# A change to a kernel

A Trainium2 kernel in raw Bass. Each change is traced through the code before it is run; then its result is given, and at the end why.

## The inputs

From the reference program:

~~~python
D_MODEL = 1024
BATCH = 1
SEQ = 2048
DEPTH = 1
DEC_BATCH = 1
DEC_SEQ = 64
PAST_LEN = 1024
CHUNK = 64
N_BRANCH = 4
W_BR = D_MODEL // 2
GMLP_CHUNK = 128
GMLP_HEADS = 4
GMLP_HD = W_BR // GMLP_HEADS
CONV_K = 31
POOL_WINDOWS = (2, 4, 8, 16)
POOL_GROUPS = len(POOL_WINDOWS)
POOL_GD = W_BR // POOL_GROUPS
POOL_STATE = max(POOL_WINDOWS) - 1
SHORT_K = 3
N_PARTS = 12
N_IN = N_PARTS * W_BR + N_BRANCH * D_MODEL
SPLITS = tuple(W_BR * i for i in range(1, N_PARTS + 1))
EPS = 1e-6
kernel_name = 'hybrid_gated_branch_streaming_step'
_drawn_inputs = setup_inputs
def setup_inputs(seed: int = 0) -> dict:
    key = jax.random.key(seed)
    ks = jax.random.split(key, 22)
    n = jax.random.normal
    f32 = jnp.float32
    return {
        'x_prompt': n(ks[0], (BATCH, SEQ, D_MODEL), f32),
        'x_sample': n(ks[1], (DEC_BATCH, DEC_SEQ, D_MODEL), f32),
        'state_conformer_conv': 0.5 * n(ks[2], (DEPTH, DEC_BATCH, CONV_K - 1, W_BR), f32),
        'state_pool': n(ks[3], (DEPTH, DEC_BATCH, POOL_STATE, W_BR), f32),
        'state_short_conv': 0.5 * n(ks[4], (DEPTH, DEC_BATCH, SHORT_K - 1, W_BR), f32),
        'g_pre': 1.0 + 0.05 * n(ks[5], (DEPTH, D_MODEL), f32),
        'g_post': 1.0 + 0.05 * n(ks[6], (DEPTH, D_MODEL), f32),
        'w_in': n(ks[7], (DEPTH, D_MODEL, N_IN), f32) * D_MODEL ** -0.5,
        'b_gate': 0.02 * n(ks[8], (DEPTH, N_BRANCH * D_MODEL), f32),
        'ln_v_g': 1.0 + 0.05 * n(ks[9], (DEPTH, W_BR), f32),
        'ln_v_b': 0.02 * n(ks[10], (DEPTH, W_BR), f32),
        'w_s': n(ks[11], (DEPTH, GMLP_HEADS, GMLP_CHUNK, GMLP_CHUNK), f32) * GMLP_CHUNK ** -0.5,
        'b_s': 1.0 + 0.1 * n(ks[12], (DEPTH, GMLP_HEADS, GMLP_CHUNK), f32),
        'conv_b_w': n(ks[13], (DEPTH, CONV_K, W_BR), f32) * CONV_K ** -0.5,
        'conv_b_bias': 0.02 * n(ks[14], (DEPTH, W_BR), f32),
        'ln_b_g': 1.0 + 0.05 * n(ks[15], (DEPTH, W_BR), f32),
        'ln_b_b': 0.02 * n(ks[16], (DEPTH, W_BR), f32),
        'pool_w': n(ks[17], (DEPTH, POOL_GROUPS, POOL_GD, POOL_GD), f32) * POOL_GD ** -0.5,
        'pool_scale': 1.0 + 0.1 * n(ks[18], (DEPTH, W_BR), f32),
        'conv_d_w': n(ks[19], (DEPTH, SHORT_K, W_BR), f32) * SHORT_K ** -0.5,
        'w_branch': n(ks[20], (DEPTH, N_BRANCH, W_BR, D_MODEL), f32) * W_BR ** -0.5,
        'w_out': n(ks[21], (DEPTH, D_MODEL, D_MODEL), f32) * D_MODEL ** -0.5,
    }
def setup_inputs(seed=0):
    import zlib
    import numpy as np
    out = dict(_drawn_inputs(seed))
    spreads = {}
    factors = {'state_short_conv': 8.768,
     'b_gate': 8.0,
     'ln_v_b': 2.725,
     'conv_b_bias': 6.788,
     'ln_b_g': 3.954,
     'ln_b_b': 23.286,
     'state_pool': 3.302,
     'pool_scale': 3.015,
     'b_s': 3.374}
    for name, (base, spread) in spreads.items():
        noise = np.random.default_rng([zlib.crc32(name.encode()), seed]).standard_normal(out[name].shape)
        drawn = base * np.exp(spread * noise) if base else spread * noise
        out[name] = __import__('jax').numpy.asarray(drawn.astype(out[name].dtype))
    for name, factor in factors.items():
        out[name] = (out[name] * factor).astype(out[name].dtype)
    return out
~~~

## The kernel

This version passes the check below. Parts that the changes do not touch are left out, as marked.

~~~python
import concourse.bass as bass
from concourse import mybir
F32 = mybir.dt.float32
F32R = mybir.dt.float32r
ALU = mybir.AluOpType
ACT = mybir.ActivationFunctionType
P = 128
DM = 1024
WB = 512
SEQ = 2048
DEC = 64
KT = DM // P
CT = WB // P
CK = 31
CH = CK - 1
PH = 15
SH = 2
EPS = 1e-6
BLK = 512
NBLK = SEQ // BLK
# ... lines 21 to 28 stand in the diff
    UNIT0[_n], MAIN0[_n] = _u, _m
    _u += _c
    _m += _c // 2 if _n[0] == "G" else _c
UPB, MAIN = _u, _m
NU = UPB * NBLK
A_U, A_V, A_Z, B_A, B_B, B_Z, C_X, C_Z, D_B, D_C, D_X, D_Z = range(12)
BRANCHES = [2, 0, 3, 1]
OUTBUF = [0, 1, 0, 1]
COLS = {}
# ... lines 38 to 44 stand in the diff
def half_unit(u):
    r = u % UPB
    return any(n[0] == "G" and UNIT0[n] <= r < UNIT0[n] + c and (r - UNIT0[n]) % 2 for n, c in SECTIONS)
def unit_tiles(u):
    return CT if half_unit(u) else KT
def side_jobs():
# ... lines 51 to 56 stand in the diff
                        ("H", 0 if last else 2)]:
            first[name, j + (name == "H")] = k
# ... lines 59 to 61 left out
SIDE = side_jobs()
def build(nc, x_t, w_main, w_branch, cols, rows, bs_rows, ws_t, mask_t, pool_w, ident_in,
# ... lines 64 to 66 left out
    def sb(name, shape, dt=F32, addr=None):
        n = 4
        for s in shape[1:]:
            n *= s
        if addr is None:
            addr = at[0]
            at[0] += (n + 31) // 32 * 32
        return nc.alloc_sbuf_tensor_at(name, list(shape), dt, offset=addr).ap()
    at[0] = (nc.sbuf_base + 31) // 32 * 32
    h_hi, h_lo = sb("h_hi", [P, KT, WMAX], F32R), sb("h_lo", [P, KT, WMAX], F32R)
# ... lines 77 to 83 left out
    cb = sb("cb", [P, CT, WMAX])
# ... lines 85 to 87 left out
    EL = PH + BLK + PH + DEC + 2
# ... lines 89 to 91 left out
    vT = sb("vT", [P, CT, WMAX], addr=a)
    a += CT * WMAX * 4
    win_a = sb("win_a", [P, EL], addr=a)
    pooled = [sb(f"pooled{b}", [P, WMAX], addr=a + EL * 4 + b * WMAX * 4) for b in range(2)]
    a = at[0]
    xr = sb("xr", [P, KT, WMAX])
    cpy = [sb(f"cpy{b}", [P, WMAX], addr=a + b * WMAX * 4) for b in range(2)]
# ... lines 99 to 104 stand in the diff
    sq_y = sb("sq_y", [P, WMAX], addr=a + EL * 4)
    tmp = sb("tmp", [P, WMAX])
    diag = sb("diag", [P, BLK // P + 1, P])
    ones = sb("ones", [P, P])
    mean_dm = sb("mean_dm", [P, 2])
    lnv_g_bc, lnv_b_bc = sb("lnv_g_bc", [P, WB]), sb("lnv_b_bc", [P, WB])
    bs_bc = sb("bs_bc", [P, CT, P])
    ws = sb("ws", [P, CT, P])
    poolw = sb("poolw", [P, CT, P])
    ident = sb("ident", [P, P])
    mean_mat = sb("mean_mat", [P, P])
# ... lines 116 to 124 left out
    acc = nc.alloc_psum_tensor("acc", [P, 2, 2, 512], F32).ap()
    side = nc.alloc_psum_tensor("side", [P, 2, 1024], F32).ap()
# ... lines 127 to 132 left out
    acc_free = [sem(f"acc_free{s}") for s in range(2)]
    side_done, side_free = sem("side_done"), sem("side_free")
    z_sig_ready, sig_used = sem("z_sig_ready"), sem("sig_used")
    cpy_used, ext_used = sem("cpy_used"), sem("ext_used")
    vn_ready, pooled_ready, sums_ready = sem("vn_ready"), sem("pooled_ready"), sem("sums_ready")
# ... lines 138 to 145 left out
    states_ready, states_stored, v_stored = sem("states_ready"), sem("states_stored"), sem("v_stored")
# ... lines 147 to 154 left out
    def accv(s, j):
        if j == NBLK - 1:
            return acc[:, s, :, 0:WMAX // 2]
        return acc[:, s, 0, :]
    def tv(ap, j):
        if j == NBLK - 1:
            return ap[:, 0:WMAX].rearrange("p (a b) -> p a b", a=2)
        return ap[:, 0:BLK]
# ... lines 163 to 167 left out
        for t0, n, c0 in segments(j, hist):
# ... lines 169 to 173 left out
    def side_pieces(j):
        return [(0, BLK), (BLK, DEC)] if j == NBLK - 1 else [(0, BLK)]
    def c1(name, i=0):
        return col[:, bass.ds(COLS[name] + i, 1)]
    def f(ap):
        return ap.bitcast(F32)
    TPB = BLK // P
# ... lines 181 to 183 left out
    def load_x(eng, j):
        for b in range(KT // 2):
            eng.dma_start(xr[:, 2 * b:2 * b + 2, 0:width(j)],
                          x_t[:, 2 * b:2 * b + 2, j * BLK:j * BLK + width(j)]).then_inc(x_loaded[b], 16)
    def each(eng, start, end, body):
        if end - start == 1:
            body(start)
        else:
            with eng.Fori(start, end) as i:
                body(i)
# ... lines 194 to 196 left out
    def _(sp):
        def load(u, r, src, n):
            if not isinstance(u, int) or u >= RING:
                sp.wait_ge(w_lo_done, u - RING + 1)
            sp.dma_start(w_raw[r % RING][:, 0:n], src).then_inc(w_landed[r % RING], 16)
        load_x(sp, 0)
        for b in range(KT // 2 - 1):
            sp.wait_ge(x_loaded[b], 16)
        for j in range(NBLK):
# ... lines 206 to 212 stand in the diff
                            if r % 2 == 0:
# ... lines 214 to 220 stand in the diff
                    def body(i):
                        for r in range(4):
                            src = w_main[bass.ds(MAIN0[name] + i * 4 + r, 1), :, :].rearrange("o p n -> (o p) n")
                            load(u0 + i * 4 + r, r, src, DM)
# ... lines 225 to 230 left out
    def _(pool):
        def lo(u, r, n, first=False):
# ... lines 233 to 236 left out
        def tick(u, r, like):
            if not isinstance(u, int) or u + AHEAD < NU:
                lo(u + AHEAD, r + AHEAD, unit_tiles(like + AHEAD) * P)
        powers = [0]
        def power(n, rows=P):
            powers[0] += 1
            pool.wait_ge(msq_ready, powers[0])
            pool.tensor_tensor(rstd[0:rows, 0:n], msq[0:rows, 0:n], nhalf[0:rows, 0:n],
                               ALU.pow).then_inc(rstd_ready, 1)
# ... lines 246 to 262 left out
        for j in range(NBLK):
            last = j == NBLK - 1
            for name, count in SECTIONS:
                u0 = j * UPB + UNIT0[name]
                def body(i, like=0):
# ... lines 268 to 295 stand in the diff
            pool.wait_ge(y_scaled, m // 2 + 1)
            pool.tensor_tensor(xr[:, m, :], xr[:, m, :], yT[:, m, :], ALU.add).then_inc(y_odd_ready, 1)
    @blk.scalar
    def _(act):
        def hi(u, r, n, first=False):
            s = r % RING
            act.wait_ge(w_landed[s], (u // RING + 1) * 16 if isinstance(u, int) else u)
            act.activation(w_hi[s][:, 0:n], w_raw[s][:, 0:n], ACT.Copy).then_inc(w_hi_done, 1)
        def tick(u, r, like):
            if isinstance(u, int) and u + AHEAD >= NU:
                return
            s = (r + AHEAD) % RING
            n = unit_tiles(like + AHEAD) * P
            if not isinstance(u, int) or u >= 1:
                act.wait_ge(acc_done, u)
            act.wait_ge(w_landed[s], (u - r) * (16 // RING) + ((r + AHEAD) // RING + 1) * 16)
            act.activation(w_hi[s][:, 0:n], w_raw[s][:, 0:n], ACT.Copy).then_inc(w_hi_done, 1)
        def done(u):
            act.wait_ge(acc_done, u + 1)
        def sigmoid(j, u, r, q, par, ready, bias=0.0):
            done(u)
# ... lines 317 to 322 stand in the diff
            a, b = Y_GROUPS[g]
            act.wait_ge(y_ready, j * KT + b)
            act.dma_start(y_t[:, a:b, j * BLK:j * BLK + width(j)], xr[:, a:b, 0:width(j)]).then_inc(y_stored, 16)
        def h_part(j, k):
            act.wait_ge(xs_ready, j * KT + k + 1)
            w = width(j)
            act.activation(h_hi[:, k, 0:w], xr[:, k, 0:w], ACT.Copy).then_inc(h_hi_done, 1)
        for dst, src in [(ident[:, :], ident_in), (col[:, :], cols)]:
# ... lines 331 to 338 left out
        for dst, src in [(bs_bc[:, :, :], bs_rows.partition_broadcast(P)),
                         (ws[:, :, :], ws_t), (tmp[:, 0:P], mask_t), (poolw[:, :, :], pool_w),
                         (smp_g[:, :, :], st_conv), (smp_c[:, :, :], st_pool), (smp_d[:, :, :], st_short),
                         (lnv_g_bc[:, :], rows[0:WB].partition_broadcast(P)),
                         (lnv_b_bc[:, :], rows[WB:2 * WB].partition_broadcast(P))]:
# ... lines 344 to 349 left out
        for j in range(NBLK):
# ... lines 351 to 371 left out
            u0 = ub + UNIT0["C"]
            for r in range(8):
# ... lines 374 to 376 left out
                if r % 4 < 2:
# ... lines 378 to 380 left out
                    pcs = pieces(j, PH)
                    for n, (t0, m, c0, b, a0) in enumerate(pcs):
# ... lines 383 to 389 stand in the diff
                c = r // 2
                tick(u, r, u)
                if r % 2 == 0:
                    done(u)
                    if j * 8 + c >= 2:
# ... lines 395 to 416 stand in the diff
                    u = u0 + i * 4 + r
                    tick(u, r, u0 + like * 4 + r)
                    if r == 0:
                        done(u)
# ... lines 421 to 442 stand in the diff
                tick(u, r, u)
                done(u)
                act.wait_ge(sig_used, q0 + 56 + r - 1)
                act.activation(tv(sig[r % 2], j), accv(r % 2, j), ACT.Square).then_inc(sq_ready, 1)
                act.activation(tv(yT[:, r, :], j), accv(r % 2, j), ACT.Copy,
                               scale=c1("g_post", r)).then_inc(acc_free[r % 2], 1)
# ... lines 449 to 460 left out
        for dst, src in [(conv_p, halo_g), (pool_p, halo_c), (short_p, halo_d),
                         (conv_s, smp_g), (pool_s, smp_c), (short_s, smp_d)]:
# ... lines 463 to 466 left out
    def _(dve):
# ... lines 468 to 495 left out
        def ready_at(s, half):
            dve.wait_ge(acc_free[s], half + 1)
# ... lines 498 to 507 left out
        def conv_step(j, t):
            dve.drain()
            for c in range(CT):
                for t0, n, c0 in segments(j, CH):
                    src = glu[:, c, bass.ds(c0 - CH + t, n)]
                    dst = cb[:, c, t0:t0 + n]
                    if isinstance(t, int) and t == 0:
                        dve.tensor_scalar(dst, src, c1("conv_w", c * CK), c1("conv_bias", c), ALU.mult, ALU.add)
                    else:
                        dve.scalar_tensor_tensor(dst, src, c1("conv_w", c * CK + t), dst, ALU.mult, ALU.add)
# ... lines 518 to 537 left out
        dve.drain().then_inc(side_free, 1)
        dve.wait_ge(const_loaded, 16 * 9)
        dve.tensor_tensor(ws[:, :, :], ws[:, :, :], tmp[:, 0:P].unsqueeze(1).to_broadcast([P, CT, P]), ALU.mult)
        dve.wait_ge(halo_zeroed, 1)
        dve.drain().then_inc(const_ready, 1)
        for j in range(NBLK):
            last = j == NBLK - 1
            ub = j * UPB
            w = width(j)
            dve.wait_ge(acc_done, ub + 2)
# ... lines 548 to 551 left out
            for c in range(CT):
# ... lines 553 to 555 left out
                for t0, m, c0, b, a0 in pieces(j, CH):
                    ins = dve.tensor_tensor(glu[:, c, c0:c0 + m], acc[:, 1, b, a0:a0 + m],
# ... lines 558 to 560 left out
                if j:
# ... lines 562 to 564 left out
                    else:
                        if c == 1:
                            dve.wait_ge(xres_loaded, 16 * j)
                            dve.wait_ge(side_done, k + 2)
                        for m in range(*Y_GROUPS[c - 1]):
                            y_chunk(j - 1, m, k + 1)
                        if c == 3:
                            dve.drain().then_inc(side_free, 1)
            dve.drain()
# ... lines 574 to 581 stand in the diff
                if t == TPB:
                    return side[0:DEC, (k + 2) % 2, 0:WB]
# ... lines 584 to 590 left out
            dve.tensor_scalar(msq[:, 0:TPB], mv[:, 0:TPB, 1], EPS, None, ALU.add).then_inc(msq_ready, 1)
# ... lines 592 to 594 left out
                dve.wait_ge(y_stored, 16 * len(Y_GROUPS) * j)
# ... lines 596 to 611 stand in the diff
                dve.drain()
                dve.bn_aggr(mv[0:DEC, TPB, :], stats[0:DEC, TPB, :])
                dve.drain()
                dve.tensor_scalar(msq[0:DEC, 0:1], mv[0:DEC, TPB, 1:2], EPS, None, ALU.add).then_inc(msq_ready, 1)
                msqs[0] += 1
# ... lines 617 to 623 stand in the diff
                length = BLK + PH + (PH + DEC if last else 0)
                ready_at(c % 2, (ub + UNIT0["C"]) // 2 + c // 2 * 2)
                src, bufs = e, [win_a, win_b]
                for s in range(c + 1):
# ... lines 628 to 632 left out
                    src = dst
# ... lines 634 to 650 left out
            for i in range(2):
# ... lines 652 to 656 left out
                    pool_chunk(c)
# ... lines 658 to 698 stand in the diff
                        half = i * 2 + (u0 // 2 + r)
                        ready_at(0, half)
                        dve.wait_ge(acc_done, i * 4 + (u0 + 2 * r + 2))
                        dst = merged[:, bass.ds(m, 1), 0:w].rearrange("p o w -> p (o w)")
                        if ph == 0:
                            dve.tensor_tensor(tv(dst, j), accv(1, j), tv(sig[r], j),
                                              ALU.mult).then_inc(acc_free[1], 1)
                            dve.drain().then_inc(sig_used, 1)
                        else:
                            dve.tensor_tensor(tv(tmp, j), accv(1, j), tv(sig[r], j),
                                              ALU.mult).then_inc(acc_free[1], 1)
                            dve.drain().then_inc(sig_used, 1)
                            dve.tensor_tensor(dst, dst, tmp[:, 0:w], ALU.add)
                            if ph == 3:
                                dve.drain()
                                split_merged(m)
                        if ph == 2 and not last:
                            if r == 0:
                                dve.wait_ge(x_loaded[i], 16 * (j + 2))
                            dve.drain()
                            dve.tensor_tensor(tmp[:, 0:wn], xr[:, m, 0:wn], xr[:, m, 0:wn], ALU.mult)
                            dve.drain()
                            add_square(sq_x, tmp, wn, m == 0)
# ... lines 722 to 729 stand in the diff
                    for i in range(start, end):
                        body(i)
                else:
                    each(dve, start, end, body)
            def split_merged(m):
                b, c = m // CT, m % CT
                src, hi, lo = merged[:, m, 0:w], merged_hi[b][:, c, 0:w], merged_lo[b][:, c, 0:w]
# ... lines 737 to 743 stand in the diff
                dve.tensor_copy(e[:, 0:SH], halo_d[:, i, :])
                if last:
                    dve.tensor_copy(e[:, SH + BLK:2 * SH + BLK], smp_d[:, i, :])
                half = u // 2 + 2 * i
                ready_at(0, half)
                dve.wait_ge(acc_done, u + 4 * i + 2)
                for t0, m, c0, b, a0 in pieces(j, SH):
                    ins = dve.tensor_tensor(e[:, c0:c0 + m], acc[:, 1, b, a0:a0 + m], cpy[par][:, t0:t0 + m],
# ... lines 752 to 754 left out
                for tap in range(3):
                    for t0, m, c0 in segments(j, SH):
                        src, dst = e[:, c0 - SH + tap:c0 - SH + tap + m], tmp[:, t0:t0 + m]
                        if tap == 0:
                            dve.tensor_scalar(dst, src, c1("short_w", i * 3), None, ALU.mult)
                        else:
                            dve.scalar_tensor_tensor(dst, src, c1("short_w", i * 3 + tap), dst, ALU.mult, ALU.add)
                    dve.drain()
# ... lines 763 to 805 stand in the diff
                                  ALU.mult).then_inc(ln_ready, 1)
            dve.drain().then_inc(side_free, 1)
            for c in range(CT):
                u = ub + UNIT0["Z"] + c
                dve.wait_ge(lnsig_ready, j * CT + c + 1)
                dve.tensor_scalar(cb[:, c, 0:w], cb[:, c, 0:w], c1("ln_g", c), c1("ln_b", c), ALU.mult, ALU.add)
                dve.drain()
# ... lines 813 to 825 stand in the diff
            if not last:
                rstd_rows(j + 1, SIDE["H", j + 1])
            merge(3, 1, 2)
            if not last:
                dve.wait_ge(side_done, SIDE["H", j + 1] + 2)
# ... lines 831 to 851 left out
    def _(pe):
        def run_unit(j, u, half, r, rhs_hi, rhs_lo, nk, per_k=None):
            s, slot = r % 2, r % RING
            if not isinstance(half, int) or half >= 1:
                pe.wait_ge(acc_free[s], half)
            pe.wait_ge(w_lo_done, u + 1)
            for k in range(nk):
                if per_k:
                    per_k(k)
                wk = slice(k * P, (k + 1) * P)
                for n, (wt, mv_) in enumerate([(w_hi, rhs_hi), (w_hi, rhs_lo), (w_lo, rhs_hi)]):
                    for b, (t0, m) in enumerate(tiles(j)):
                        ins = pe.matmul(acc[:, s, b, 0:m], wt[slot][:, wk], mv_[:, k, t0:t0 + m],
                                        start=(k == 0 and n == 0), stop=(k == nk - 1 and n == 2))
            ins.then_inc(acc_done, 1)
        def section(j, name, start, end, body):
            u0 = j * UPB + UNIT0[name]
            if j == 0 and name == "B":
                for i in range(start, end):
                    body(i, u0 + 4 * i, u0 // 2 + 2 * i)
            else:
                each(pe, start, end, lambda i: body(i, i * 4 + u0, i * 2 + u0 // 2))
        def full(j):
            return lambda i, u, half, r: run_unit(j, u + r, half + r // 2, r, h_hi, h_lo, KT)
        def slot_free(k):
            if not isinstance(k, int) or k >= 2:
                pe.wait_ge(side_free, k - 1)
        def sum_job(j, k, src, mean):
            slot_free(k)
            for t in range(n_tok(j)):
                n = rows_of(t)
                ins = pe.matmul(side[0:n, k % 2, t:t + 1], src[:, t * P:t * P + n], mean, start=True, stop=True)
            ins.then_inc(side_done, 1)
# ... lines 885 to 908 left out
        for j in range(NBLK):
            last = j == NBLK - 1
            w = width(j)
            ub = j * UPB
            for r in range(8):
# ... lines 914 to 918 left out
                if j and r == 3:
# ... lines 920 to 961 stand in the diff
                for t in range(n_tok(j)):
                    n = rows_of(t)
# ... lines 964 to 970 stand in the diff
                    for r in (0, 2):
                        run_unit(j, u + r, half + r // 2, r, h_hi, h_lo, KT)
# ... lines 973 to 984 stand in the diff
                for r in range(4):
# ... lines 986 to 1000 stand in the diff
            gated(3, 1, 2)
# ... lines 1002 to 1006 left out
            for m in range(KT):
# ... lines 1008 to 1011 left out
                for k in range(KT):
                    if m == 0:
                        pe.wait_ge(merge_ready, j * KT + k + 1)
                    for n, (wt, parts) in enumerate([(w_hi, merged_hi), (w_hi, merged_lo), (w_lo, merged_hi)]):
                        for b, (t0, mm) in enumerate(tiles(j)):
                            ins = pe.matmul(acc[:, s, b, 0:mm], wt[slot][:, k * P:(k + 1) * P],
# ... lines 1018 to 1026 left out
def kernel(x_prompt, x_sample, state_conformer_conv, state_pool, state_short_conv, g_pre, g_post, w_in,
# ... lines 1028 to 1034 left out
        return w[:, c0:c0 + P].reshape(k, P, P).transpose(1, 0, 2).reshape(P, k * P)
    w_in, w_br, w_o = (np.asarray(a)[0] for a in (w_in, w_branch, w_out))
# ... lines 1037 to 1043 stand in the diff
            main += [part(A_V, c) for c in range(CT)]
        elif name == "C":
# ... lines 1046 to 1050 left out
        elif name == "Z":
            main += [part(B_Z, c) for c in range(CT)]
# ... lines 1053 to 1065 stand in the diff
        "w_main": np.stack(main),
        "w_branch": np.stack([tiles_of(w_br[b], m * P) for b in BRANCHES for m in range(KT)]),
# ... lines 1068 to 1078 left out
    ins, args = {}, []
    for name, a in arrays.items():
        a = np.ascontiguousarray(a)
        ins[f"in_{name}"] = a
        args.append(nc.dram_tensor(f"in_{name}", a.shape, mybir.dt.from_np(a.dtype), kind="ExternalInput").ap())
    for name, shape in _OUTS:
        args.append(nc.dram_tensor(f"out_{name}", shape, F32, kind="ExternalOutput").ap())
# ... lines 1086 to 1094 left out
~~~

## The check

Each version is built for the chip and then run in the instruction-level simulator with its race detector on. The run must end, and the outputs must be finite and agree with the reference within bounds. A version can fail by a data race, a semaphore race, a deadlock, NaN or inf, wrong values, a read of memory that it has not written, or a refusal by the build. The simulator fills memory that was never written with NaN and refuses most reads of bytes that still belong to an earlier tile. The race detector takes semaphore waits and drains, with what follows from them, as order. Queue order serves between TensorE's matmuls and transposes, except in the row-tile case below; on another engine it does not order a compute instruction's write after an earlier compute instruction's read, whatever the distance. It also counts as data races, when nothing orders them, two engines on one PSUM bank and 32-partition quadrant, reads included; two matmuls from different row tiles of one tiling mode into one bank and quadrant; and two Pool instructions in which different Q7 cores both read or both write the same 16 partitions, the cores being counted from each operand's start partition. A wait on an engine's compute instruction covers its earlier compute instructions. Most reads of SBUF or PSUM bytes last written under another tensor's name are refused, padding included.

## Change 1, to the kernel above

~~~diff
--- before.py
+++ after.py
@@ -21,8 +21,9 @@
 WMAX = BLK + DEC
 RING = 4
 AHEAD = RING - 1
-SECTIONS = [("B", 8), ("V", 4), ("C", 8), ("M", 8), ("G0", 16), ("D", 16), ("G1", 16), ("Z", 4),
-            ("G2", 16), ("G3", 16), ("O", 8)]
+SECTIONS = [("B", 8), ("V", 4), ("C", 8), ("M", 8), ("G0", 16), ("D", 16), ("G1", 16),
+            ("G2", 12), ("Z", 4), ("G2b", 4), ("G3", 16), ("O", 8)]
+GATED = {"G0": (0, 0), "G1": (1, 0), "G2": (2, 0), "G2b": (2, 6), "G3": (3, 0)}
 UNIT0, MAIN0 = {}, {}
 _u = _m = 0
 for _n, _c in SECTIONS:
@@ -38,7 +39,7 @@
 _o = 0
 for _n, _c in [("b_gate", 4 * KT), ("conv_w", CT * CK), ("conv_bias", CT), ("ln_g", CT), ("ln_b", CT),
                ("pool_scale", CT), ("short_w", CT * 3), ("g_pre", KT), ("g_post", KT),
-                ("inv_count", 16)]:
+                ("inv_count", 16), ("lnv_g", CT), ("lnv_b", CT)]:
     COLS[_n] = _o
     _o += _c
 NCOLS = _o
@@ -51,6 +52,8 @@
     first, k = {}, 0
     first["H", 0] = k
     k += 2
+    first["K", 0] = k
+    k += 1
     for j in range(NBLK):
         last = j == NBLK - 1
         for name, n in [("Y", 2 if j else 0), ("V", 3 if last else 2), ("P", CT), ("M", CT), ("L", 3),
@@ -99,6 +102,7 @@
     win_b = sb("win_b", [P, EL], addr=a + 2 * WMAX * 4)
     v_n = sb("v_n", [P, BLK // P + 1, WB], addr=a + KT * WMAX * 4 - (BLK // P + 1) * WB * 4)
     sig = [sb(f"sig{b}", [P, WMAX]) for b in range(2)]
+    zc = [sb(f"zc{b}", [P, WMAX]) for b in range(2)]
     a = at[0]
     ext = [sb(f"ext{b}", [P, EL]) for b in range(2)]
     sq_x = sb("sq_x", [P, WMAX], addr=a)
@@ -206,7 +210,7 @@
             for name, count in SECTIONS:
                 u0 = j * UPB + UNIT0[name]
                 if name[0] == "G":
-                    ph = int(name[1])
+                    ph, m0 = GATED[name]
                     def body(i):
                         for r in range(4):
                             m = i * 2 + r // 2
@@ -214,7 +218,7 @@
                                 src = w_main[bass.ds(MAIN0[name] + m, 1), :, :].rearrange("o p n -> (o p) n")
                                 load(u0 + i * 4 + r, r, src, DM)
                             else:
-                                src = w_branch[bass.ds(ph * KT + m, 1), :, :].rearrange("o p n -> (o p) n")
+                                src = w_branch[bass.ds(ph * KT + m0 + m, 1), :, :].rearrange("o p n -> (o p) n")
                                 load(u0 + i * 4 + r, r, src, WB)
                     each(sp, 0, count // 4, body)
                 else:
@@ -268,28 +272,32 @@
                     for r in range(4):
                         tick(u0 + i * 4 + r, r, u0 + like * 4 + r)
                 n = count // 4
-                if name in ("B", "O"):
+                if name in ("B", "C", "O"):
                     for r in range(count):
                         tick(u0 + r, r, u0 + r)
                         if name == "B" and j and r == 1:
                             power(TPB + 1)
+                        if name == "C" and r == 1:
+                            power(n=TPB)
+                        if name == "C" and r == 3 and last:
+                            power(1, DEC)
                         if name == "O" and not last:
                             h_part(j + 1, r)
                 elif n == 1:
                     body(0)
+                elif name == "G2":
+                    each(pool, 0, n - 1, body)
+                    for r in range(4):
+                        tick(u0 + 4 * n - 4 + r, r, u0 + 4 * n - 4 + r)
+                        if r == 1:
+                            power(TPB + 1)
                 else:
                     first = int(name == "G3" and not last)
                     if first:
                         body(0)
                         power(TPB + 1)
                     each(pool, first, n - 1, body)
-                    if name == "G1":
-                        power(TPB + 1)
                     body(n - 1, n - 1)
-                if name == "V":
-                    power(n=TPB)
-                    if last:
-                        power(1, DEC)
         power(TPB + 1)
         pool.wait_ge(xres_loaded, 16 * NBLK)
         for m in range(1, KT, 2):
@@ -317,6 +325,9 @@
             if not isinstance(q, int) or q >= 2:
                 act.wait_ge(sig_used, q - 1)
             act.activation(tv(sig[par], j), accv(r % 2, j), ACT.Sigmoid, bias=bias).then_inc(ready, 1)
+        def sigmoid_and_copy(j, u, r, q, par, bias=0.0):
+            sigmoid(j, u, r, q, par, z_sig_ready, bias)
+            act.activation(tv(zc[par], j), accv(r % 2, j), ACT.Copy).then_inc(acc_free[r % 2], 1)
         def load_xres(j):
             act.dma_start(xr[:, :, 0:width(j)], x_t[:, :, j * BLK:j * BLK + width(j)]).then_inc(xres_loaded, 16)
         def store_y(j, g):
@@ -383,7 +394,7 @@
                         ins = act.activation(ext[c % 2][:, c0:c0 + m], acc[:, r % 2, b, a0:a0 + m], ACT.Copy)
                     ins.then_inc(acc_free[r % 2], 1)
                 else:
-                    sigmoid(j, u, r, q0 + 4 + c, c % 2, z_sig_ready)
+                    sigmoid_and_copy(j, u, r, q0 + 4 + c, c % 2)
             u0 = ub + UNIT0["M"]
             for r in range(8):
                 u = u0 + r
@@ -395,22 +406,24 @@
                         act.wait_ge(cpy_used, j * 8 + c - 1)
                     act.activation(tv(cpy[c % 2], j), accv(0, j), ACT.Copy).then_inc(acc_free[0], 1)
                 else:
-                    sigmoid(j, u, r, q0 + 8 + c, c % 2, z_sig_ready)
+                    sigmoid_and_copy(j, u, r, q0 + 8 + c, c % 2)
                 if last and r == 1:
                     act.wait_ge(vn_ready, j + 1)
-                    act.dma_start(v_s, v_n[0:DEC, TPB, :]).then_inc(v_stored, 16)
-            def gates(ph, qg):
-                u0 = ub + UNIT0[f"G{ph}"]
+                    act.dma_start(v_s, lnv_g_bc[0:DEC, :]).then_inc(v_stored, 16)
+            def gates(name, qg):
+                u0, n = ub + UNIT0[name], dict(SECTIONS)[name] // 4
+                ph, m0 = GATED[name]
                 def body(i, like=0):
                     for r in range(4):
                         tick(u0 + i * 4 + r, r, u0 + like * 4 + r)
                         if r % 2 == 0:
                             m = i * 2 + r // 2
                             sigmoid(j, u0 + i * 4 + r, r, q0 + qg + m, (r // 2) % 2, acc_free[0],
-                                    c1("b_gate", BRANCHES[ph] * KT + m))
-                each(act, 0, 3, body)
-                body(3, 3)
-            gates(0, 12)
+                                    c1("b_gate", BRANCHES[ph] * KT + m0 + m))
+                if n > 1:
+                    each(act, 0, n - 1, body)
+                body(n - 1, n - 1)
+            gates("G0", 12)
             u0 = ub + UNIT0["D"]
             def body_d(i, par, like):
                 for r in range(4):
@@ -421,22 +434,27 @@
                         act.wait_ge(cpy_used, i + (j * 8 + 4 - 1))
                         act.activation(tv(cpy[par], j), accv(0, j), ACT.Copy).then_inc(acc_free[0], 1)
                     if r == 3:
-                        sigmoid(j, u, r, q0 + 20 + i, par, z_sig_ready)
+                        sigmoid_and_copy(j, u, r, q0 + 20 + i, par)
             for i in range(4):
                 body_d(i, i % 2, i)
-            gates(1, 24)
+            if not last:
+                act.wait_ge(cpy_used, j * 8 + 8)
+                load_x(act, j + 1)
+            gates("G1", 24)
+            gates("G2", 32)
             u0 = ub + UNIT0["Z"]
             for r in range(4):
                 tick(u0 + r, r, u0 + r)
                 act.wait_ge(ln_ready, j * CT + r + 1)
-                act.wait_ge(sig_used, q0 + 32 + 2 * r - 1)
+                act.wait_ge(sig_used, q0 + 38 + 2 * r - 1)
                 act.activation(sig[0][:, 0:width(j)], cb[:, r, 0:width(j)], ACT.Sigmoid,
                                bias=c1("ln_b", r), scale=c1("ln_g", r)).then_inc(lnsig_ready, 1)
-                sigmoid(j, u0 + r, r, q0 + 32 + 2 * r + 1, 1, z_sig_ready)
-            if not last:
-                load_x(act, j + 1)
-            gates(2, 40)
-            gates(3, 48)
+                done(u0 + r)
+                act.wait_ge(sig_used, q0 + 38 + 2 * r)
+                act.activation(tv(sig[1], j), accv(r % 2, j), ACT.Sigmoid).then_inc(z_sig_ready, 1)
+                act.activation(tv(zc[1], j), accv(r % 2, j), ACT.Copy).then_inc(acc_free[r % 2], 1)
+            gates("G2b", 46)
+            gates("G3", 48)
             u0 = ub + UNIT0["O"]
             for r in range(8):
                 u = u0 + r
@@ -574,8 +592,15 @@
             dve.tensor_copy(halo_g[:, :, :], glu[:, :, BLK:BLK + CH])
             if last:
                 dve.tensor_copy(smp_g[:, :, :], glu[:, :, CH + BLK + DEC:2 * CH + BLK + DEC])
-            for t in range(3):
+            for t in range(4):
                 conv_step(j, t)
+            if j == 0:
+                k = SIDE["K", 0]
+                dve.wait_ge(side_done, k + 1)
+                for c in range(CT):
+                    dve.scalar_tensor_tensor(bs_bc[:, c, :], side[:, k % 2, c * P:(c + 1) * P], c1("lnv_b", c),
+                                             bs_bc[:, c, :], ALU.mult, ALU.add)
+                dve.drain().then_inc(side_free, 1)
             k = SIDE["V", j]
             dve.wait_ge(side_done, k + 2)
             def v_tile(t):
@@ -596,16 +621,10 @@
             def v_norm(t, n, r):
                 dve.tensor_scalar(v_n[0:n, t, :], v_tile(t), mv[0:n, t, 0:1], rstd[0:n, r:r + 1],
                                   ALU.subtract, ALU.mult)
-            def v_affine(t, n):
-                dve.tensor_tensor(v_n[0:n, t, :], v_n[0:n, t, :], lnv_g_bc[0:n, :], ALU.mult)
-                dve.drain()
-                dve.tensor_tensor(v_n[0:n, t, :], v_n[0:n, t, :], lnv_b_bc[0:n, :], ALU.add)
             for t in range(TPB):
                 v_norm(t, P, t)
                 if t % 2:
                     dve.drain().then_inc(side_free, 1)
-            for t in range(TPB):
-                v_affine(t, P)
             if last:
                 dve.wait_ge(side_done, k + 3)
                 dve.bn_stats(stats[0:DEC, TPB, :], v_tile(TPB))
@@ -617,7 +636,9 @@
                 dve.wait_ge(rstd_ready, msqs[0])
                 v_norm(TPB, DEC, 0)
                 dve.drain().then_inc(side_free, 1)
-                v_affine(TPB, DEC)
+                dve.tensor_tensor(lnv_g_bc[0:DEC, :], v_n[0:DEC, TPB, :], lnv_g_bc[0:DEC, :], ALU.mult)
+                dve.drain()
+                dve.tensor_tensor(lnv_g_bc[0:DEC, :], lnv_g_bc[0:DEC, :], lnv_b_bc[0:DEC, :], ALU.add)
             dve.drain().then_inc(vn_ready, 1)
             def pool_chunk(c):
                 e = ext[c % 2]
@@ -658,41 +679,45 @@
                 for c in (2 * i, 2 * i + 1):
                     u = ub + UNIT0["C"] + 4 * i + 2 + c % 2
                     dve.wait_ge(z_sig_ready, j * 16 + c + 1)
-                    dve.tensor_tensor(tv(sig[c % 2], j), accv(u % 2, j), tv(sig[c % 2], j),
-                                      ALU.mult).then_inc(acc_free[u % 2], 1)
+                    ready_at(u % 2, u // 2)
                     k = SIDE["P", j] + c
                     dve.wait_ge(side_done, k + 1)
                     dve.drain()
                     dve.scalar_tensor_tensor(tmp[:, 0:w], side[:, k % 2, 0:w], c1("pool_scale", c),
                                              sig[c % 2][:, 0:w], ALU.mult, ALU.mult)
                     dve.drain().then_inc(side_free, 1)
+                    dve.tensor_tensor(tmp[:, 0:w], tmp[:, 0:w], zc[c % 2][:, 0:w], ALU.mult)
+                    dve.drain()
                     result(j, 0, c, before=sig_used)
-                    conv_step(j, 3 + c)
             for c in range(CT):
                 u = ub + UNIT0["M"] + 2 * c
                 k = SIDE["M", j] + c
                 dve.wait_ge(side_done, k + 1)
                 dve.drain()
-                dve.tensor_tensor(tmp[:, 0:BLK].rearrange("p (a t) -> p a t", t=P),
-                                  side[:, k % 2, 0:BLK].rearrange("p (a t) -> p a t", t=P),
-                                  bs_bc[:, c, :].unsqueeze(1).to_broadcast([P, TPB, P]), ALU.add)
+                dve.scalar_tensor_tensor(tmp[:, 0:BLK].rearrange("p (a t) -> p a t", t=P),
+                                         side[:, k % 2, 0:BLK].rearrange("p (a t) -> p a t", t=P), c1("lnv_g", c),
+                                         bs_bc[:, c, :].unsqueeze(1).to_broadcast([P, TPB, P]), ALU.mult, ALU.add)
                 if last:
-                    dve.tensor_tensor(tmp[:, BLK:WMAX], side[:, k % 2, BLK:WMAX], bs_bc[:, c, 0:DEC], ALU.add)
+                    dve.scalar_tensor_tensor(tmp[:, BLK:WMAX], side[:, k % 2, BLK:WMAX], c1("lnv_g", c),
+                                             bs_bc[:, c, 0:DEC], ALU.mult, ALU.add)
                 dve.drain().then_inc(side_free, 1)
                 ready_at(0, u // 2)
                 dve.tensor_tensor(tmp[:, 0:w], tmp[:, 0:w], cpy[c % 2][:, 0:w], ALU.mult)
                 dve.drain().then_inc(cpy_used, 1)
                 dve.wait_ge(z_sig_ready, j * 16 + 4 + c + 1)
-                dve.tensor_tensor(tv(sig[c % 2], j), accv(1, j), tv(sig[c % 2], j),
-                                  ALU.mult).then_inc(acc_free[1], 1)
-                dve.drain()
+                ready_at(1, u // 2)
                 dve.tensor_tensor(tmp[:, 0:w], tmp[:, 0:w], sig[c % 2][:, 0:w], ALU.mult)
+                dve.drain()
+                dve.tensor_tensor(tmp[:, 0:w], tmp[:, 0:w], zc[c % 2][:, 0:w], ALU.mult)
                 dve.drain().then_inc(sig_used, 1)
                 result(j, 1, c)
-                conv_step(j, 7 + c)
+                if c % 2:
+                    conv_step(j, 4 + c // 2)
             wn = width(min(j + 1, NBLK - 1))
-            def merge(ph, start, end, with_conv=False):
+            def merge(ph, start, end, conv_at=None):
                 u0 = ub + UNIT0[f"G{ph}"]
+                if ph == 2 and start == 3:
+                    u0 = ub + UNIT0["G2b"] - 12
                 def body(i):
                     for r in range(2):
                         m = i * 2 + r
@@ -722,8 +747,8 @@
                         if ph == 3 and not last and i >= 2:
                             for k in (2 * (m - CT), 2 * (m - CT) + 1):
                                 x_scaled(j + 1, k, SIDE["H", j + 1] + 1)
-                        if with_conv:
-                            conv_step(j, m + 11)
+                        if conv_at is not None:
+                            conv_step(j, m + conv_at)
                         dve.drain()
                 dve.drain()
                 if ph >= 2:
@@ -737,7 +762,7 @@
                 dve.tensor_copy(hi, src)
                 dve.drain()
                 dve.tensor_tensor(lo, src, f(hi), ALU.subtract).then_inc(merge_ready, 1)
-            merge(0, 0, 4, with_conv=True)
+            merge(0, 0, 4, conv_at=6)
             def body_d(i, par):
                 u = ub + UNIT0["D"]
                 e = ext[0]
@@ -763,43 +788,45 @@
                 dve.tensor_copy(halo_d[:, i, :], e[:, BLK:BLK + SH])
                 if last:
                     dve.tensor_copy(smp_d[:, i, :], e[:, SH + BLK + DEC:2 * SH + BLK + DEC])
-                conv_step(j, 19 + 3 * i)
                 dve.wait_ge(acc_done, u + 4 * i + 3)
                 dve.tensor_tensor(tv(tmp, j), accv(0, j), tv(tmp, j), ALU.mult).then_inc(acc_free[0], 1)
-                conv_step(j, 20 + 3 * i)
+                conv_step(j, 14 + 2 * i)
                 dve.wait_ge(z_sig_ready, j * 16 + 8 + i + 1)
-                dve.tensor_tensor(tv(sig[par], j), accv(1, j), tv(sig[par], j),
-                                  ALU.mult).then_inc(acc_free[1], 1)
+                ready_at(1, half + 1)
                 dve.drain()
                 dve.tensor_tensor(tmp[:, 0:w], tmp[:, 0:w], sig[par][:, 0:w], ALU.mult)
+                dve.drain()
+                dve.tensor_tensor(tmp[:, 0:w], tmp[:, 0:w], zc[par][:, 0:w], ALU.mult)
                 dve.drain().then_inc(sig_used, 1)
                 result(j, 0, i)
-                conv_step(j, 21 + 3 * i)
+                conv_step(j, 15 + 2 * i)
             for i in range(CT):
                 body_d(i, i % 2)
+            merge(1, 0, 4, conv_at=22)
+            conv_step(j, 30)
             dve.drain()
-            dve.tensor_tensor(win_b[:, 0:w], cb[:, 0, 0:w], cb[:, 1, 0:w], ALU.add)
+            dve.tensor_tensor(sq_y[:, 0:w], cb[:, 0, 0:w], cb[:, 1, 0:w], ALU.add)
             for c in (2, 3):
                 dve.drain()
-                ins = dve.tensor_tensor(win_b[:, 0:w], win_b[:, 0:w], cb[:, c, 0:w], ALU.add)
+                ins = dve.tensor_tensor(sq_y[:, 0:w], sq_y[:, 0:w], cb[:, c, 0:w], ALU.add)
             ins.then_inc(sums_ready, 1)
-            merge(1, 0, 1)
+            merge(2, 0, 1)
             k = SIDE["L", j]
             dve.wait_ge(side_done, k + 1)
             for c in range(CT):
                 dve.tensor_tensor(cb[:, c, 0:w], cb[:, c, 0:w], side[:, k % 2, 0:w], ALU.subtract)
             dve.drain().then_inc(side_free, 1)
-            dve.tensor_tensor(win_b[:, 0:w], cb[:, 0, 0:w], cb[:, 0, 0:w], ALU.mult)
+            dve.tensor_tensor(sq_y[:, 0:w], cb[:, 0, 0:w], cb[:, 0, 0:w], ALU.mult)
             for c in (1, 2, 3):
                 dve.tensor_tensor(tmp[:, 0:w], cb[:, c, 0:w], cb[:, c, 0:w], ALU.mult)
                 dve.drain()
-                ins = dve.tensor_tensor(win_b[:, 0:w], win_b[:, 0:w], tmp[:, 0:w], ALU.add)
+                ins = dve.tensor_tensor(sq_y[:, 0:w], sq_y[:, 0:w], tmp[:, 0:w], ALU.add)
                 if c < 3:
                     dve.drain()
             ins.then_inc(sums_ready, 1)
-            merge(1, 1, 3)
+            merge(2, 1, 2)
             rstd_rows(j, k + 1)
-            merge(1, 3, 4)
+            merge(2, 2, 3)
             dve.wait_ge(side_done, k + 3)
             for c in range(CT):
                 dve.tensor_tensor(cb[:, c, 0:w], cb[:, c, 0:w], side[:, (k + 2) % 2, 0:w],
@@ -813,13 +840,14 @@
                 dve.tensor_tensor(tmp[:, 0:w], cb[:, c, 0:w], sig[0][:, 0:w], ALU.mult)
                 dve.drain().then_inc(sig_used, 1)
                 dve.wait_ge(z_sig_ready, j * 16 + 12 + c + 1)
-                dve.tensor_tensor(tv(sig[1], j), accv(u % 2, j), tv(sig[1], j), ALU.mult).then_inc(acc_free[u % 2], 1)
-                dve.drain()
+                ready_at(u % 2, u // 2)
                 dve.tensor_tensor(tmp[:, 0:w], tmp[:, 0:w], sig[1][:, 0:w], ALU.mult)
+                dve.drain()
+                dve.tensor_tensor(tmp[:, 0:w], tmp[:, 0:w], zc[1][:, 0:w], ALU.mult)
                 dve.drain().then_inc(sig_used, 1)
                 result(j, 1, c)
             dve.drain()
-            merge(2, 0, 4)
+            merge(2, 3, 4)
             if not last:
                 dve.drain().then_inc(sumsq_ready, 1)
             merge(3, 0, 1)
@@ -920,42 +948,40 @@
                     row_job(j - 1, SIDE["Y", j] + 1)
             if j == 0:
                 pe.wait_ge(const_ready, 1)
-            u = ub + UNIT0["V"]
+                k = SIDE["K", 0]
+                slot_free(k)
+                pe.matmul(side[:, k % 2, 0:CT * P], ones[:, :], ws[:, :, :].rearrange("p c t -> p (c t)"),
+                          start=True, stop=True).then_inc(side_done, 1)
+            uv = ub + UNIT0["V"]
             for r in range(4):
-                run_unit(j, u + r, (u + r) // 2, r, h_hi, h_lo, KT)
-            k = SIDE["V", j]
-            slot_free(k + 1)
-            for c in range(CT):
-                pe.wait_ge(acc_free[c % 2], (u + c) // 2 + 1)
-                for t in range(TPB):
-                    s = (k + t // 2) % 2
-                    ins = pe.transpose(side[:, s, t % 2 * 512 + c * P:t % 2 * 512 + (c + 1) * P],
-                                       vT[:, c, t * P:(t + 1) * P], ident[:, :])
-                    if c == CT - 1 and t % 2:
-                        ins.then_inc(side_done, 1)
-            for i in range(2):
-                for r in range(4):
-                    u = ub + UNIT0["C"] + 4 * i + r
-                    run_unit(j, u, u // 2, r, h_hi, h_lo, KT)
-                    if last and i == 0 and r == 0:
-                        k = SIDE["V", j] + 2
-                        slot_free(k)
-                        for c in range(CT):
-                            ins = pe.transpose(side[0:DEC, k % 2, c * P:(c + 1) * P], vT[:, c, BLK:WMAX],
-                                               ident[:, :])
-                        ins.then_inc(side_done, 1)
-                    if r >= 2:
-                        c = 2 * i + r - 2
-                        k = SIDE["P", j] + c
-                        slot_free(k)
-                        pe.wait_ge(pooled_ready, j * CT + c + 1)
-                        for t0, m in side_pieces(j):
-                            ins = pe.matmul(side[:, k % 2, t0:t0 + m], poolw[:, c, :], pooled[c % 2][:, t0:t0 + m],
-                                            start=True, stop=True)
-                        ins.then_inc(side_done, 1)
-            for c in range(CT):
-                u = ub + UNIT0["M"] + 2 * c
-                run_unit(j, u, u // 2, u % RING, h_hi, h_lo, KT)
+                run_unit(j, uv + r, (uv + r) // 2, r, h_hi, h_lo, KT)
+            def v_job():
+                k = SIDE["V", j]
+                slot_free(k + 1)
+                for c in range(CT):
+                    pe.wait_ge(acc_free[c % 2], (uv + c) // 2 + 1)
+                    for t in range(TPB):
+                        s = (k + t // 2) % 2
+                        ins = pe.transpose(side[:, s, t % 2 * 512 + c * P:t % 2 * 512 + (c + 1) * P],
+                                           vT[:, c, t * P:(t + 1) * P], ident[:, :])
+                        if c == CT - 1 and t % 2:
+                            ins.then_inc(side_done, 1)
+            def v_sample_job():
+                k = SIDE["V", j] + 2
+                slot_free(k)
+                for c in range(CT):
+                    ins = pe.transpose(side[0:DEC, k % 2, c * P:(c + 1) * P], vT[:, c, BLK:WMAX],
+                                       ident[:, :])
+                ins.then_inc(side_done, 1)
+            def p_job(c):
+                k = SIDE["P", j] + c
+                slot_free(k)
+                pe.wait_ge(pooled_ready, j * CT + c + 1)
+                for t0, m in side_pieces(j):
+                    ins = pe.matmul(side[:, k % 2, t0:t0 + m], poolw[:, c, :], pooled[c % 2][:, t0:t0 + m],
+                                    start=True, stop=True)
+                ins.then_inc(side_done, 1)
+            def m_job(c):
                 k = SIDE["M", j] + c
                 slot_free(k)
                 pe.wait_ge(vn_ready, j + 1)
@@ -964,7 +990,23 @@
                     ins = pe.matmul(side[:, k % 2, t * P:t * P + n], v_n[0:n, t, c * P:(c + 1) * P],
                                     ws[0:n, c, 0:n], start=True, stop=True)
                 ins.then_inc(side_done, 1)
-                run_unit(j, u + 1, u // 2, (u + 1) % RING, h_hi, h_lo, KT)
+            for r in range(8):
+                u = ub + UNIT0["C"] + r
+                run_unit(j, u, u // 2, r, h_hi, h_lo, KT)
+                if r == 0:
+                    v_job()
+                if r == 2 and last:
+                    v_sample_job()
+                if r in (4, 5):
+                    p_job(r - 4)
+            for r in range(8):
+                u = ub + UNIT0["M"] + r
+                run_unit(j, u, u // 2, u % RING, h_hi, h_lo, KT)
+                if r < 2:
+                    p_job(2 + r)
+                if r in (2, 4, 6):
+                    m_job(r // 2 - 1)
+            m_job(3)
             def gated(ph, start, end):
                 b = OUTBUF[ph]
                 def body(i, u, half):
@@ -973,12 +1015,15 @@
                         run_unit(j, u + r + 1, half + r // 2, r + 1, out_hi[b], out_lo[b], CT)
                 if start == 0:
                     pe.wait_ge(res_ready, 16 * j + 4 * ph + 4)
-                section(j, f"G{ph}", start, end, body)
+                if ph == 2 and start == 3:
+                    body(0, ub + UNIT0["G2b"], (ub + UNIT0["G2b"]) // 2)
+                else:
+                    section(j, f"G{ph}", start, end, body)
             def l_job(k, n):
                 slot_free(k)
                 pe.wait_ge(sums_ready, n)
                 for t0, m in side_pieces(j):
-                    ins = pe.matmul(side[:, k % 2, t0:t0 + m], mean_mat[:, :], win_b[:, t0:t0 + m],
+                    ins = pe.matmul(side[:, k % 2, t0:t0 + m], mean_mat[:, :], sq_y[:, t0:t0 + m],
                                     start=True, stop=True)
                 ins.then_inc(side_done, 1)
             def body4(i, u, half):
@@ -986,15 +1031,16 @@
                     run_unit(j, u + r, half + r // 2, r, h_hi, h_lo, KT)
             gated(0, 0, 4)
             section(j, "D", 0, 4, body4)
-            gated(1, 0, 1)
+            gated(1, 0, 4)
+            gated(2, 0, 1)
             l_job(SIDE["L", j], 2 * j + 1)
-            gated(1, 1, 3)
+            gated(2, 1, 2)
             pe.wait_ge(sums_ready, 2 * j + 2)
-            sum_job(j, SIDE["L", j] + 1, win_b, mean_mat[:, 0:1])
-            gated(1, 3, 4)
+            sum_job(j, SIDE["L", j] + 1, sq_y, mean_mat[:, 0:1])
+            gated(2, 2, 3)
             row_job(j, SIDE["L", j] + 2)
             section(j, "Z", 0, 1, body4)
-            gated(2, 0, 4)
+            gated(2, 3, 4)
             gated(3, 0, 1)
             if not last:
                 square_job(j + 1, SIDE["H", j + 1], sq_x)
@@ -1037,7 +1083,7 @@
     part = lambda p, c: tiles_of(w_in, p * WB + c * P)
     gate = lambda b, m: tiles_of(w_in, 12 * WB + b * DM + m * P)
     main = []
-    for name, _ in SECTIONS:
+    for name, n in SECTIONS:
         if name == "B":
             main += [part(p, c) for c in range(CT) for p in (B_B, B_A)]
         elif name == "V":
@@ -1053,13 +1099,14 @@
         elif name == "O":
             main += [tiles_of(w_o, m * P) for m in range(KT)]
         else:
-            main += [gate(BRANCHES[int(name[1])], m) for m in range(KT)]
+            ph, m0 = GATED[name]
+            main += [gate(BRANCHES[ph], m0 + m) for m in range(n // 2)]
     chan = lambda a: np.asarray(a).reshape(-1, P).T
     taps = lambda a: np.asarray(a)[0].reshape(-1, CT, P).transpose(2, 1, 0)
     inv_count = np.broadcast_to(1.0 / np.arange(1, 17, dtype=np.float32), (P, 16))
     cols = np.concatenate([chan(b_gate), taps(conv_b_w).reshape(P, -1), chan(conv_b_bias), chan(ln_b_g),
                            chan(ln_b_b), chan(pool_scale), taps(conv_d_w).reshape(P, -1), chan(g_pre),
-                           chan(g_post), inv_count], axis=1)
+                           chan(g_post), inv_count, chan(ln_v_g), chan(ln_v_b)], axis=1)
     arrays = {
         "x_t": np.concatenate([np.asarray(x_prompt)[0], np.asarray(x_sample)[0]]).T.reshape(KT, P, -1)
                  .transpose(1, 0, 2),
~~~

### Trace

1. The hunks, in order.
- SECTIONS splits G2 into G2 (12 units) and G2b (4) around Z; GATED is new; COLS gains lnv_g and lnv_b; SIDE gains job K.
- New buffers `zc[0..1]`. SP branch index gains `m0`.
- Pool: C joins B and O in the branch that writes out each tick, the V powers move into C, and the L power moves into G2.
- ACT: `sigmoid_and_copy` fills zc and frees acc; gates take names; `load_x` moves after D; Z uses q 38 to 45.
- DVE: the conv steps are redistributed, K folds lnv_b into bs_bc, v_affine goes, zc replaces acc reads, and LN sums move from win_b to sq_y.
- PE: K job; V, P and M jobs are placed later; G1 becomes whole and G2 is split. Host: weights and cols follow.

2. Unit numbers. B 0, V 8, C 12, M 20, G0 28, D 44, G1 60, G2 76, Z 88, G2b 92, G3 96, O 112, UPB 120. All starts are multiples of 4, so slots and acc parities hold. Merge with `start == 3` uses u0 = 92-12 = 80; i=3 gives unit 92 and half 46. PE uses 92 and 46 too. Host supplies 12//2=6 gate tiles, then 2 from m0=6; SP reads branch rows ph*8+6+m. The bias index also adds 6. These agree.

3. sig counter. C 4-7, M 8-11, G0 12-19, D 20-23, G1 24-31, G2 32-37, Z 38-45, G2b 46-47, G3 48-55. Z r=0 waits for 37 uses, covering q 36, the last sig[0] user. The second Z sigmoid has q=39 and waits `q0 + 38 + 2 * r` = 38, covering q 37 on sig[1]. G2b q=46 waits 45, covering q 44. No slot is overwritten early.

4. Is zc safe? Writer: ACT Copy, after a sigmoid which waits until q-2 was used. Readers: DVE after `ready_at(u % 2, u // 2)`, i.e. acc_free >= u//2+1, which the Copy itself posts. In M, D and Z `sig_used` rises on a drain after the zc multiply. In C, `result(..., before=sig_used)` runs after the multiply and a drain; its body is left out, but its increment cannot precede the call. In D, unit u+4i+3 has index half+1, matching `ready_at(1, half + 1)`. Both readers of a z unit's result in acc are now ACT, in sequence, so DVE no longer reads that result and no bank conflict arises between ACT and DVE over it.

5. Could acc_free, now fed by ACT and DVE, be met by the wrong increment? Unit u waits acc_free[s] >= u//2, so every earlier unit of that parity must have been freed first. Increments on one semaphore are therefore serial.

6. K job. `SIDE["K", 0]` = 2, slot 0; slot_free(2) waits side_free >= 1. Output is 512 fp32 in one bank. DVE waits side_done >= 3, reads PSUM as one tensor input, updates bs_bc in place with disjoint c, and drains into side_free. V takes 3 and 4; `slot_free(k + 1)` = slot_free(4) waits 3, covering K. ws is masked before const_ready, which PE awaits. Algebra: sum_s (g v + b) ws = g*sum(v ws) + b*sum(ws), which the M step computes per channel partition. For the 64-row sample the full column sum equals the 64-row one only if the mask zeroes s > t; the mask's contents are left out, though a causal mask is the natural reading of a masked token mix.

7. Removed affine and the v_s output. For the last block, v_norm, drain, then lnv_g_bc = v_n*lnv_g_bc, drain, plus lnv_b_bc, drain with vn_ready. ACT waits vn_ready before its DMA. The tile has no other printed reader afterwards.

8. Conv taps: 0-3, then 4 and 5 in M (c=1,3), 6-13 in G0, 14-21 in D, 22-29 in G1, 30 alone. That is 31, each once. Each begins with a drain. Where a conv_step disappeared in C, the loop's own `dve.drain()` precedes the next tmp write; in M likewise. In D the tap loop ends with a drain before tmp is multiplied.

9. Earlier `load_x`. It overwrites xr, beneath cpy, win_b and v_n. `cpy_used >= j*8+8` means four M and four D uses are done. By then DVE has waited for each M job's side_done, so PE has finished with v_n; win_b was last used in pooling, since LN now uses sq_y. `merge(2, 0, 1)` waits x_loaded[0] at 16*(j+2), and the load is queued before G1. Ordered.

10. sq_y lies at ext[1]'s bytes, with EL = 608 against WMAX 576, so sq_x below it is clear. D uses ext[0] only, and pooling with ext[1] ended earlier. The second sq_y write follows side_done k+1 of l_job. sum_job reads it before the squares of the O units can rewrite it, through rstd_rows.

11. Deadlock, V: pool powers after tick C r=1, which needs unit 12 done and ACT's hi for unit 16. PE runs unit 12, then v_job; nothing there needs DVE's norm. Sample: v_sample_job follows unit 14, whose bank ACT frees; pool's power follows tick 15, needing acc_done 15, unit 14. vT aliases win_a and pooled, and DVE waits the sample transpose before pool_chunk.

12. Deadlock, P and M: p_job(0), p_job(1) follow units 16, 17. Unit 18's z copy waits q 4 used, available from P0. p_job(2) follows unit 20, before the ACT sigmoid of unit 21, which waits c=2. m_job(0) follows unit 22, m_job(1) unit 24, and ACT's cpy for r=6 waits cpy 1 used. No cycle. L: the power follows tick 76+9, needing unit 84 done; PE reaches 84 after sum_job, and ACT's hi needs q 34 used, from merge(2,1,2). No cycle.

13. Pool powers stay in order Y, V, sample, L, H, as DVE posts them. zc adds 4608 bytes and the columns 32; the total cannot be formed because several allocations are left out.

14. Weighing: no printed line breaks. The riskiest new access is the early load of xr over v_n, closed by `act.wait_ge(cpy_used, j * 8 + 8)` behind the M jobs' side_done waits. What remains open is SBUF space and the mask. The forecast is a pass.

Verdict before the run: it passes the check (chance of passing: 77 in 100).

### Result

The version passed the check. It also gave the right result on a Trainium2 chip.

## Why change 1 passed

A near version deadlocked:

~~~text
DeadlockException: Deadlock detected!
simulate(): machine quiescent with 21 timeline(s) still parked — deadlock:
  core 0 I-10336: parked on SemWait { wait: SyncWait { sync_type: semaphore, id: 112, ant_name: Some("acc_free1"), wait_mode: sem_ge_imm, wait_value: Some(1), wait_reg: None }, receive_overhead_ns: 12 }
  core 0 I-142: parked on SemWait { wait: SyncWait { sync_type: semaphore, id: 105, ant_name: Some("w_lo_done"), wait_mode: sem_ge_imm, wait_value: Some(8), wait_reg: None }, receive_overhead_ns: 0 }
[cut]
~~~

From that version to this one:

~~~diff
--- before.py
+++ after.py
@@ -559,10 +559,4 @@
         dve.wait_ge(halo_zeroed, 1)
         dve.drain().then_inc(const_ready, 1)
-        k = SIDE["K", 0]
-        dve.wait_ge(side_done, k + 1)
-        for c in range(CT):
-            dve.scalar_tensor_tensor(bs_bc[:, c, :], side[:, k % 2, c * P:(c + 1) * P], c1("lnv_b", c),
-                                     bs_bc[:, c, :], ALU.mult, ALU.add)
-        dve.drain().then_inc(side_free, 1)
         for j in range(NBLK):
             last = j == NBLK - 1
@@ -601,4 +595,11 @@
             for t in range(4):
                 conv_step(j, t)
+            if j == 0:
+                k = SIDE["K", 0]
+                dve.wait_ge(side_done, k + 1)
+                for c in range(CT):
+                    dve.scalar_tensor_tensor(bs_bc[:, c, :], side[:, k % 2, c * P:(c + 1) * P], c1("lnv_b", c),
+                                             bs_bc[:, c, :], ALU.mult, ALU.add)
+                dve.drain().then_inc(side_free, 1)
             k = SIDE["V", j]
             dve.wait_ge(side_done, k + 2)
~~~

The place that could most easily have broken is where DVE first needs PE's new K product. PE issues `pe.matmul(side[:, k % 2, 0:CT * P], ones[:, :], ws...` only after its loop over the eight B units. The B units need DVE: its loop waits `dve.wait_ge(acc_done, ub + 2)` and forms `glu` from `acc[:, 1, ...]`; that bank's release is on left-out lines, likely DVE's.

The near version put `dve.wait_ge(side_done, k + 1)`, which is `side_done >= 3`, right after `const_ready`, before that loop. DVE then waited for K while PE could not finish the B units. The message fits: a wait for `acc_free1` to reach 1 is likely PE at B unit 3, whose half is 1. The wait for `w_lo_done` to reach 8 is likely SP loading unit 11, since `u - RING + 1` is 8. The message names neither engine nor a DVE wait.

This version puts the K block under `if j == 0:` after the four `glu` chunks and conv taps 0 to 3, so the banks are released first. It still precedes the V wait, and PE's `slot_free(4)` needs `side_free >= 3`, which counts K's release. The rule comes from the code: an in-order engine must not wait for a product queued behind work that needs a release which the engine itself makes only after that wait.

The trace in hindsight. Step 6 decided it only in part: it fixed K's slot, `side_done >= 3` and the release counts, but did not place DVE's wait against the B units. Steps 11 and 12 tested cycles for V, P, M and L, not K, so the cycle shown by the near version went untested; step 14 ranked the early `xr` load instead. One sentence of step 11 is false: `vT` does not alias `win_a` and `pooled`, since `a += CT * WMAX * 4` steps past all of `vT` before those two are placed; the result did not turn on it. Steps 4, 6, 8, 11 and 13 lean on left-out lines: `result`'s body, the mask, Pool's `lo` and the allocations. The pass, with the right result on the chip, settles the mask and SBUF doubts for this kernel.

To carry over. When a one-time product is added between two in-order engines, check that the consumer's wait does not stand before work on which the producer's earlier queue entries depend.
